# A change to a kernel

A Trainium2 kernel in raw Bass. Each change is traced through the code before it is run; then its result is given, and at the end why.

## The inputs

From the reference program:

~~~python
D_MODEL = 1024
BATCH = 1
SEQ = 512
DEPTH = 2
N_MIXERS = 2
PLE_DIM = 256
ATT_HEADS = 16
ATT_HEAD_DIM = 64
ATT_WIDTH = ATT_HEADS * ATT_HEAD_DIM
QUERY_BLOCK = 128
REC_HEADS = 8
REC_KEY_DIM = 128
REC_VAL_DIM = 128
REC_WIDTH = REC_HEADS * REC_KEY_DIM
REC_VWIDTH = REC_HEADS * REC_VAL_DIM
CHUNK = 64
N_ATT_LAYERS = (DEPTH + 1) // 2
N_REC_LAYERS = DEPTH // 2
EPS = 1e-6
DEPTH_2 = 1
GRID_W = 64
F32 = jnp.float32
HY_WIDTH = D_MODEL // 4
NA_HEAD_DIM = 64
NA_WIDTH = D_MODEL // 2
NA_HEADS = NA_WIDTH // NA_HEAD_DIM
POOL_WIDTH = D_MODEL // 4
POOL_WINDOWS = (2, 4, 8, 16)
POOL_GROUPS = len(POOL_WINDOWS)
POOL_GROUP_DIM = POOL_WIDTH // POOL_GROUPS
IN_WIDTH = 3 * HY_WIDTH + 3 * NA_WIDTH + POOL_WIDTH
SHORT_CONV = 3
FILTER_EMB = 33
FILTER_BANDS = (FILTER_EMB - 1) // 2
FILTER_HIDDEN = 64
DECAY_FAST = 0.3
DECAY_SLOW = 1.5
DECAY_TARGET = 1e-2
NA_KH_MAX = 8
NA_KW = 16
N_EXPERTS = 16
EC_CAPACITY = 2
EXPERT_FF = 2 * D_MODEL
_drawn_inputs = setup_inputs
def setup_inputs(seed=0):
    out = dict(first_inputs(seed))
    for name, value in second_inputs(seed + 1).items():
        if name != "x":
            out[name + "_2"] = value
    return out
def setup_inputs(seed=0):
    import zlib
    import numpy as np
    out = dict(_drawn_inputs(seed))
    spreads = {}
    factors = {'norm1_g_2': 3.758,
     'hy_short_b_2': 5.734,
     'hy_f_b1_2': 7.269,
     'hy_f_b2_2': 6.978,
     'hy_f_freq_2': 8.0,
     'na_rpb_2': 8.0,
     'mix_norm_g_2': 5.281,
     'norm2_g_2': 6.831,
     'final_g_2': 2.952}
    for name, (base, spread) in spreads.items():
        noise = np.random.default_rng([zlib.crc32(name.encode()), seed]).standard_normal(out[name].shape)
        drawn = base * np.exp(spread * noise) if base else spread * noise
        out[name] = __import__('jax').numpy.asarray(drawn.astype(out[name].dtype))
    for name, factor in factors.items():
        out[name] = (out[name] * factor).astype(out[name].dtype)
    return out
~~~

## The kernel

This version passes the check below. Parts that the changes do not touch are left out, as marked.

~~~python
from contextlib import ExitStack
import numpy as np
import concourse.bass as bass
from concourse import mybir
F32 = mybir.dt.float32
I32 = mybir.dt.int32
ALU = mybir.AluOpType
ACT = mybir.ActivationFunctionType
AX = mybir.AxisListType.X
P = 128
T = 512
TT = T // P
# ... lines 13 to 21 left out
NE = 16
CAP = 64
FF = 2048
PAIRS = NE // 2
# ... lines 26 to 32 left out
def constants():
# ... lines 34 to 36 left out
    causal[:, T - P:] = np.where(r[None, :] > r[:, None], NEG, 0.0)
# ... lines 38 to 40 left out
    def window(first_query, first_key, keys):
        query, key = first_query + col[:, None], first_key + np.arange(keys)[None, :]
        start = np.clip(query - 8, 0, GW - 16)
        return np.where((key >= start) & (key < start + 16), 0.0, NEG).astype(np.float32)
    window = np.concatenate([window(16, 8, 32), window(0, 0, 24), window(48, 40, 24)], axis=1)
    slots = np.broadcast_to(np.arange(1, CAP + 1, dtype=np.float32), (P, CAP))
    slot = (np.arange(P) % CAP + 1).astype(np.float32)[:, None]
# ... lines 48 to 50 left out
        half = 1 << level
# ... lines 52 to 76 left out
    return {"table": f(table), "masks": masks.reshape(P, -1), "dft": f(dft), "inverse": f(inverse), "filter_z": f(z),
# ... lines 78 to 120 left out
def psum_jobs():
# ... lines 122 to 180 left out
        for part in "abcd":
# ... lines 182 to 235 left out
    for i in range(TT):
        yield ("v2", i), "act"
    for j in range(2):
        for part in range(2):
            yield ("H", j, part), "dve"
    for i in range(TT):
        yield ("zt", i), "act"
    for j in range(2):
        for part in range(2):
            yield ("Z", j, part), "dve"
    yield from scores(0)
    for m in range(1, NH // 2 + 1):
        if m < NH // 2:
            yield ("q2", m), "act"
            yield ("k2", m), "dve"
        else:
            for n in range(2):
                yield ("pooled", n), "dve"
            for n in range(2):
                yield ("conv", n), "dve"
        for h in (2 * m - 2, 2 * m - 1):
            yield ("pt2", h, 0), "act"
            yield ("pt2", h, 1), "dve"
        if m < NH // 2:
            yield from scores(m)
        yield ("o2", m - 1), "dve"
    yield from out2(0, 0)
    yield ("stat",), "act"
    yield from out2(0, 1)
    for i in range(1, TT):
        yield from out2(i, 0)
        yield from rows(("u", 3, i - 1), "dve", "act")
        yield from out2(i, 1)
        yield ("router", i - 1), "dve"
    yield from rows(("u", 3, TT - 1), "dve", "act")
# ... lines 271 to 277 stand in the diff
EXPERT_SLABS = [(kind, e, r) for kind, e in EXPERT_ORDER for r in range(8 if kind == "up" else 4)
                if (kind, e, r) not in (("up", 0, LOOSE), ("down", 1, 3))]
SLAB_NUMBER = {name: n for n, name in enumerate(EXPERT_SLABS)}
FREED_EARLY = {}
for _kind, _e, _r in EXPERT_SLABS:
    if (_kind == "up" and _r < 6 and _r % 2 == 1) or (_kind == "down" and _r < 3):
        FREED_EARLY[_kind, _e, _r] = len(FREED_EARLY) + 1
def moe_jobs():
    def gathered(q):
        for half in range(2):
            yield ("xs", q, half), "dve"
        yield ("affs", q), "dve"
    def added(q, halves=(0, 1)):
        for i in range(TT):
            for half in halves:
                yield ("add", q, i, half), "dve"
    yield ("xs", 0, 0), "dve"
    yield ("xs", 0, 1), "dve"
    yield ("affs", 0), "dve"
# ... lines 297 to 303 stand in the diff
            if e % 2 == 1 and q + 1 < PAIRS:
                yield from gathered(q + 1)
            if e == 1:
                yield ("where", 0), "dve"
            for b in range(4):
# ... lines 309 to 318 stand in the diff
        yield from added(PAIRS - 1, (half,))
def two_blocks(nc, a, out):
    ctx = ExitStack()
    with ctx:
        def sb(name, cols, dt=F32, rows=P):
            return ctx.enter_context(nc.sbuf_tensor(name, [rows, cols], dt))
        def sem(name):
            return ctx.enter_context(nc.semaphore(name))
        arena = sb("arena", 49152)
        def cut(off, *dims, rows=P):
            n = int(np.prod(dims))
            v = arena[0:rows, off:off + n]
            if len(dims) == 2:
                return v.rearrange("p (a b) -> p a b", a=dims[0])
            if len(dims) == 3:
                return v.rearrange("p (a b c) -> p a b c", a=dims[0], b=dims[1])
            return v
        H = cut(0, TT, D)
        UT0, UT = cut(28672, KT, T), cut(12288, KT, T)
        tri = [0, 128, 384, 768]
        v0 = cut(32768, TT, D)
        U0 = cut(36864, TT, D)
        q0, k0 = [cut(40960 + T * n, T) for n in range(2)], [cut(41984 + T * n, T) for n in range(2)]
        key_bias, masked_bias = [cut(43008 + T * n, T) for n in range(2)], [cut(44032 + T * n, T) for n in range(2)]
        g0 = [cut(45056 + 512 * n, T) for n in range(2)]
        prob0 = [46080, 46080 + 1280]
        pt0 = [24576, 24576 + 1280]
        logf0 = [cut(46080 + T * n, T, rows=AH) for n in range(3)] + [cut(48640, T, rows=AH)]
        mixT = [cut(4096, KT, T), cut(16384, KT, T)]
        half_sums = [cut(36864 + 1024 * n, 4, 256) for n in range(4)]
        w_sums = [[cut(at + 512 * n, 4, P) for n in range(3)] for at in (27136, 8192)]
        first_c, sum_2, sum_3, sum_4 = [[cut(9728 + 512 * n + 256 * b, 256) for b in range(2)] for n in range(4)]
        hT2 = cut(28672, KT, T)
        i1_sums = [cut(36864 + 1024 * n, 4, 256) for n in range(4)]
        i1_weights = [cut(16384 + 2048 * n, 4, 512) for n in range(3)]
# ... lines 354 to 359 left out
        junk = cut(46080, D)
        pT = [cut(47104, 2, T), cut(38912, 2, T)]
        i1 = cut(28672, TT, D)
        q1, k1, b1 = [[cut(43008 + 1024 * n + T * s, T) for s in range(2)] for n in range(3)]
        expo = [cut(20480 + 3584 * n, 2, LEVELS, T // 2) for n in range(2)]
        kl1 = cut(8192, LEVELS, T // 2)
        masks = cut(9984, LEVELS, P).bitcast(I32)
        k1r = [cut(10880 + 256 * n, 2, P) for n in range(2)]
        sT1 = [cut(27648, TT, P), cut(28160, TT, P)]
        qd1, kd1 = cut(11776, T), cut(46080, T)
        kw1, st1 = cut(46592, 3, P), cut(46976, 3, P)
        onorm, osq1, gate1 = cut(47360, TT, P), cut(47872, TT, P), cut(48384, T)
        logf1, other1 = [cut(36864 + T * n, T) for n in range(2)], cut(37888, T)
        zc, fwout = cut(39936, T, rows=33), cut(40448, T, rows=64)
        sine_x, sine_r, sine_1, sine_2 = [cut(off, T, rows=64) for off in (40960, 41472, 41984, 39936)]
        decay, hs, fh = cut(32768, TT, T), cut(34816, TT, T), cut(47104, TT, T)
        hy = cut(28672, 6, T + 2)
        v2 = cut(32768, TT, T)
        q2 = [cut(36864 + 1024 * n, T) for n in range(2)]
        k2 = [cut(37376 + 1024 * n, T) for n in range(2)]
        raw2 = cut(38912, NH, 256)
        odd_sum = [cut(31760 + 256 * n, 256) for n in range(2)]
        zrow, tmp2 = cut(40960, TT, 256), cut(41984, TT, 256)
        tmpA, tmpB = cut(41984, T), cut(42496, T)
        praw, psum_t, pdiff, invc = cut(43008, 2, T), cut(44032, T + 16), cut(44560, 2, T), cut(45584, 2, T)
        bias2 = [43008, 43008 + 640]
        strip_at, strip_w, strip_key, strip_bias = (0, 192, 448, 704), (192, 256, 256, 192), (0, 64, 192, 320), (256, 0, 0, 448)
        prob2 = [16384, 16384 + 896]
        pt2 = [18176, 18176 + 1024]
        mixT2 = cut(8192, KT, T)
        sq_hy, sq_pool, sq_na = cut(40960, 2, T), cut(45584, 2, T), cut(47104, NH // 2, T)
        hn, hnT = cut(32768, TT, D), cut(36864, KT, T)
        loose_down, row_junk = cut(32768, 4, D), cut(45056, D)
        affT, scratchT, selT, posT = [cut(off, T, rows=NE) for off in (47104, 48640, 45568, 45056)]
# ... lines 394 to 400 stand in the diff
        yrow, ohT = cut(47616, D), cut(48640, T)
        rows_out, last_junk = cut(32768, TT, D), cut(44032, 512)
        WIN = 80
        tab = sb("tab", P + T + T + WIN + CAP + 1)
        hT[NE - 2] = tab[:, P:P + 1024].rearrange("p (a b) -> p a b", a=16)
        ident, causal, reset = tab[:, 0:P], tab[:, P:P + T], tab[:, P + T:P + 2 * T]
        window, slots = tab[:, P + 2 * T:P + 2 * T + WIN], tab[:, P + 2 * T + WIN:P + 2 * T + WIN + CAP]
        slot_of = tab[:, P + 2 * T + WIN + CAP:P + 2 * T + WIN + CAP + 1]
        cols = sb("cols", 93)
        pscale = cols[:, 91:93]
        gain_rows = cols[:, 83:91]
        gain_u = [cols[:, 0:8], cols[:, 8:16], cols[:, 16:24], cols[:, 24:32]]
        gain_mix = cols[:, 32:40]
        hyw = [cols[:, 40 + 6 * n:46 + 6 * n] for n in range(4)]
        skip = cols[:, 64:66]
        lb0, lb1 = cols[:, 66:74], cols[:, 74:82]
        rgain = cols[:, 82:83]
        small = sb("small", 352)
        ss, rstd = small[:, 0:12], small[:, 12:24]
        mx = small[:, 24:32]
        mx_last = small[:, 200:208]
        nmx = small[:, 32:40]
        rs = small[:, 40:48]
        rinv = small[:, 48:52]
        lw = [small[:, 52 + 8 * n:60 + 8 * n] for n in range(5)]
        eb1 = small[:, 92:96]
        aff = small[:, 96:160]
        pos = small[:, 284:348]
        rmax, rsumr = small[:, 224:228], small[:, 228:232]
        top8 = small[0:NE, 232:240]
        mean, root = small[:, 240:252], small[:, 252:264]
        minus_half, inv_256, inv_512 = small[:, 264:265], small[:, 265:266], small[:, 266:267]
        affs = [small[:, 267:271], small[:, 348:352]]
        tile_ss, tile_mean, tile_rstd, tile_tmp = [small[:, c:c + 12] for c in (272, 160, 172, 184)]
# ... lines 435 to 454 left out
        def slab(name, src, kt, n, at, after, follows=None):
# ... lines 456 to 465 left out
        def half_slabs(tag, w, places, after, c0=0, follows=None):
# ... lines 467 to 578 left out
        yh_ready = sem("yh_ready")
        hy_edges, poolw_zero = sem("hy_edges"), sem("pool_weights_zeroed")
        rt_in, rt_exp, rt_out = sem("router_shifted"), sem("router_exponentials"), sem("affinities_ready")
        poolw_loaded = sem("pool_weights_loaded")
        final_in = sem("final_rows")
        block = ctx.enter_context(nc.Block())
        @block.sync
        def _(sp):
            def load_x(i):
                sp.dma_start(H[:, i, :], a["x"][P * i:P * i + P, :]).then_inc(x_loaded[i], 16)
            load_x(0)
            for name, (src, kt, n, at, after, loaded) in slabs.items():
                if isinstance(after, int):
                    sp.wait_ge(h_done, after)
                elif after is not None:
                    sp.wait_ge(filled, nth(after))
                if name == ("bias",):
                    sp.wait_ge(scratch_written, 32 * NH)
                    for group in range(16):
                        half, r = divmod(group, 8)
                        rows = bass.AP(a["bias_rows"].tensor, 8 * 32 * RPB_ROWS * half + 32 * r,
                                       [[32 * RPB_ROWS, 8], [16 * 32 * RPB_ROWS, NH], [1, 256]])
                        sp.dma_start(raw2[8 * group:8 * group + 8, :, :], rows).then_inc(loaded, 16)
                    continue
                sp.dma_start(cut(at, kt, n), src).then_inc(loaded, 16)
                if name == ("v0", 0):
                    for i in range(1, TT):
                        load_x(i)
            def first_rows(tag, r):
                return a[tag][0][256 * (r // 2):256 * (r // 2) + 256, :].rearrange("(p k) n -> p k n", p=P)[:, r % 2]
            def expert_slab(n):
                kind, e, r = EXPERT_SLABS[n]
                if kind == "up" and e == 0:
                    runs = (1 + (r < 4), FF // (1 + (r < 4)))
                    return (runs[0], 2, runs[1]), [first_rows(tag, r).rearrange("p (b n) -> p b n", b=runs[0]) for tag in ("w_gate_2", "w_up_2")]
# ... lines 614 to 624 stand in the diff
                if n < LOOSE:
                    sp.wait_ge(w_read, n + 5)
                elif kind == "up" and r < 6:
                    sp.wait_ge(w_read, FREED_EARLY[kind, e, r | 1] + 8)
                elif kind == "up":
                    sp.wait_ge(ff_filled, 4 * e + 4)
                elif r < 3:
                    sp.wait_ge(w_read, FREED_EARLY[kind, e, r] + 8)
                else:
                    sp.wait_ge(moe_filled, moe.nth(("y", e)))
            for n in range(len(EXPERT_SLABS)):
                if n == 0:
                    sp.wait_ge(filled, nth(("k2", NH // 2 - 1)))
                elif n == 1:
                    sp.wait_ge(filled, nth(("conv", 1)))
                elif n == 2:
                    sp.wait_ge(hy_squared, 2)
                elif n == 3:
                    sp.wait_ge(filled, nth(("o2", NH // 2 - 1)))
                elif n == 4:
                    sp.dma_start(loose_down, a["w_down_2"][1][1536:2048, :].rearrange("(p k) n -> p k n", p=P)).then_inc(down_loaded, 16)
                    sp.wait_ge(filled, nth(("out2", 3, 1, 1)))
                elif n == 7:
                    gate_row, up_row = [first_rows(tag, LOOSE) for tag in ("w_gate_2", "w_up_2")]
                    sp.dma_start(loose[0], gate_row).then_inc(last_loaded[0], 16)
                    for half in range(2):
                        sp.dma_start(loose[1 + half], up_row[:, 1024 * half:1024 * half + 1024]).then_inc(last_loaded[0], 16)
                    sp.wait_ge(filled, nth(("router", TT - 1)))
                elif n >= WRING + 4:
                    slab_free(n - WRING)
                shape, src = expert_slab(n)
                dst = cut(wring[n % WRING], *shape)
                if n < WRING - 1:
                    for part in range(2):
# ... lines 659 to 848 left out
        def _(pe):
# ... lines 850 to 1331 left out
            for i in range(TT):
                mm = pe.transpose(bank[:, NE * i:NE * i + NE], posT[:, P * i:P * i + P], ident[0:NE, 0:NE])
            mm.then_inc(filled, 1)
            pe.wait_ge(by_act, led.total["act"])
            pe.wait_ge(by_dve, led.total["dve"])
            def expert_weights(n, *shape):
                extra = 1 + (n % WRING < 4 and n >= WRING)
                pe.wait_ge(w_loaded[n % WRING], 16 * (n // WRING + 1 + extra))
                return cut(wring[n % WRING], *shape)
            def moe_bank(name):
                if moe.reused(name):
                    pe.wait_ge(*moe.freed(name))
                return moe.bank(name)
            def gather_blocks(name, first, count):
                rows = H if name[1] < 2 else hn
                if name[1] == 2:
                    pe.wait_ge(rows_kept, 1)
                bank = moe_bank(name)
                for k in range(count):
                    kq, odd = divmod(first + k, 2)
                    for i in range(TT):
                        mm = pe.matmul(bank[:, P * k:P * k + P], rows[:, i, 256 * kq + odd:256 * kq + 256:2], ohp[:, i, :],
                                       start=(i == 0), stop=(i == TT - 1))
                mm.then_inc(moe_filled, 1)
            def gather_affinities(q):
                bank = moe_bank(("affs", q))
                for n in range(2):
                    e = 2 * q + n
                    for i in range(TT):
                        for part in range(2):
                            mm = pe.matmul(bank[64 * part:64 * part + 64, 2 * n:2 * n + 2], ohp[:, i, CAP * n:CAP * n + CAP],
                                           small[:, 96 + NE * i + e:177 + i:80 - (NE - 1) * i - e], start=(i == 0), stop=(i == TT - 1))
                mm.then_inc(moe_filled, 1)
            def gather(q):
                pe.wait_ge(picks_ready, q + 1)
# ... lines 1367 to 1376 stand in the diff
                                  ).then_inc(moe_filled, 1)
            def where(q):
                bank = moe_bank(("where", q))
                for n in range(2):
                    e = 2 * q + n
                    mm = pe.matmul(bank[64 * n:64 * n + 64, :], ident[0:NE, e:e + 1].broadcast_to([NE, 64]), posT,
                                   start=True, stop=True)
                mm.then_inc(moe_filled, 1)
            def down(e):
                bank = moe_bank(("y", e))
                for b in range(4):
                    pe.wait_ge(*moe.drained(("hT", e, b)))
                    if (e, b) == (1, 3):
                        pe.wait_ge(down_loaded, 16)
                        wd = loose_down
                    else:
                        wd = expert_weights(SLAB_NUMBER["down", e, b], 4, D)
                    for j in range(4):
                        for half in range(2):
                            mm = pe.matmul(bank[64 * half:64 * half + 64, :], hT[e][:, 4 * b + j, :],
                                           wd[:, j, 512 * half:512 * half + 512],
                                           start=(b == 0 and j == 0), stop=(b == 3 and j == 3))
                    if b < 3:
                        mm.then_inc(w_read, 1)
                mm.then_inc(moe_filled, 1)
            pe.wait_ge(picks_ready, 1)
            gather_blocks(("xs", 0, 0), 0, 2)
            pe.wait_ge(*moe.drained(("xs", 0, 0)))
            for k in range(KT):
                if k == LOOSE:
                    pe.wait_ge(last_loaded[0], 48)
                else:
                    wgu = expert_weights(SLAB_NUMBER["up", 0, k], 1 + (k < 4), 2, FF // (1 + (k < 4)))
                if k == 2:
                    gather_blocks(("xs", 0, 1), 2, 2)
                    gather_affinities(0)
                    pe.wait_ge(*moe.drained(("xs", 0, 1)))
                if k == 3:
                    gather_blocks(("xs", 0, 2), 4, 4)
                if k == 4:
                    pe.wait_ge(*moe.drained(("xs", 0, 2)))
                for f in range(4):
                    for part in range(2):
                        if k == LOOSE:
                            w = (loose[0][:, 512 * f:512 * f + 512] if part == 0
                                 else loose[1 + f // 2][:, 512 * (f % 2):512 * (f % 2) + 512])
                        else:
                            w = wgu[:, f // 2, part, 512 * (f % 2):512 * (f % 2) + 512] if k < 4 else wgu[:, 0, part, 512 * f:512 * f + 512]
                        mm = pe.matmul(banks[f][64 * part:64 * part + 64, :], xs[0][:, k, 0:CAP], w, start=(k == 0), stop=(k == KT - 1))
                    if k == KT - 1:
                        mm.then_inc(ff_filled, 1)
                    elif f == 3 or (f == 1 and k < 4):
                        mm.then_inc(w_read, 1)
            for e in range(NE):
                xe = xs[(e // 2) % 2]
                if e and e % 2 == 0:
                    pe.wait_ge(*moe.drained(("xs", e // 2, 1)))
                for kq in range(4 if e else 0):
                    wg = expert_weights(SLAB_NUMBER["up", e, 2 * kq], 2, FF)
                    wu = expert_weights(SLAB_NUMBER["up", e, 2 * kq + 1], 2, FF)
                    for kk in range(2):
                        k = 2 * kq + kk
                        for f in range(4):
                            if e >= 1 and k == 0:
                                pe.wait_ge(h_ready2, 4 * (e - 1) + f + 1)
                            for part, w in ((0, wg), (1, wu)):
                                mm = pe.matmul(banks[f][64 * part:64 * part + 64, :], xe[:, k, CAP * (e % 2):CAP * (e % 2) + CAP],
                                               w[:, kk, 512 * f:512 * f + 512], start=(k == 0), stop=(k == KT - 1))
                            if k == KT - 1:
# ... lines 1446 to 1455 stand in the diff
                if e == 1:
                    where(0)
                for b in range(4):
                    pe.wait_ge(h_ready2, 4 * e + b + 1)
                    bank = moe_bank(("hT", e, b))
                    for j in range(4):
                        mm = pe.transpose(bank[:, CAP * j:CAP * j + CAP], hrow[64:P, b, j::4], ident[64:P, 64:P])
# ... lines 1463 to 1472 stand in the diff
                for b in range(4):
                    part, late = divmod(b, 2)
                    slab_ = 2 * half + part
                    pe.wait_ge(*moe.drained(("hT", NE - 1, b)))
                    if late:
                        pe.wait_ge(last_loaded[slab_], 64 if slab_ == 0 else 16)
                    else:
                        wd = expert_weights(len(EXPERT_SLABS) - 4 + slab_, 8, 512)
                    for j in range(4):
                        for c in range(2):
                            mm = pe.matmul(bank[64 * c:64 * c + 64, 0:256], hT[NE - 1][:, 4 * b + j, :],
                                           wd[:, 4 * late + j, 256 * c:256 * c + 256],
                                           start=(b == 0 and j == 0), stop=(b == 3 and j == 3))
                mm.then_inc(moe_filled, 1)
                scatter(PAIRS - 1, (half,))
        @block.scalar
        def _(act):
            junk_free = []
            def y_squares(layer, i):
                for ready in junk_free:
                    act.wait_ge(*ready)
                act.wait_ge(*drained(("out", layer, 3, i) if i < 2 else ("out", layer, 4, i - 2)))
                act.activation(junk, y[layer][:, i, :], ACT.Square, scale=1.0 / 32.0, accum_out=tile_ss[:, 2 * i:2 * i + 1]
                               ).then_inc(y_squared, 1)
                junk_free[:] = [(y_squared, 4 * layer + i + 1)]
            h_total = [0]
            def h_squares(i, ready, dst=junk):
                act.wait_ge(*ready)
                if dst is row_junk and i:
                    act.wait_ge(h_squared, h_total[0])
                if dst is junk:
                    for free in junk_free:
                        act.wait_ge(*free)
                act.activation(dst, H[:, i, :], ACT.Square, scale=1.0 / 32.0,
# ... lines 1507 to 1716 left out
                for n in range(2):
                    copy(cut(pt2[n], T), ("pt2", 2 * m - 2 + n, 0))
                if m == NH // 2:
                    for n in range(2):
                        act.wait_ge(yh_ready, n + 1)
                        act.activation(mixT2[:, n, :], hy[:, n, 0:T], ACT.Identity, scale=gain_mix[:, n:n + 1]).then_inc(mix_scaled, 1)
                        act.activation(sq_hy[:, n, :], hy[:, n, 0:T], ACT.Square).then_inc(hy_squared, 1)
                act.wait_ge(filled, nth(("o2", m - 1)))
                act.wait_ge(prod_ready, 1)
                act.activation(token_order(sq_na[:, m - 1, :]), strip_major(led.bank(("o2", m - 1))[:, :]), ACT.Square
                               ).then_inc(na_squared, 1)
            copy(mean, ("stat",), src=lambda b: b[:, 0:12])
            for i in range(TT):
                h_squares(i, drained(("out2", i, 1, 1)), row_junk)
                copy(hnT[:, 4:8, P * i:P * i + P], ("u", 3, i, 1), src=lambda b: b[:, :].rearrange("p (k t) -> p k t", k=4))
            act.wait_ge(rt_in, 1)
            act.activation(aff, aff, ACT.Exp).then_inc(rt_exp, 1)
            def weighted(e):
                if e >= 2 and e % 2 == 0:
                    act.wait_ge(moe_filled, moe.nth(("add", e // 2 - 1, TT - 1, 1)))
                act.wait_ge(moe_filled, moe.nth(("y", e)))
                act.wait_ge(*moe.drained(("affs", e // 2)))
                slots = slice(64 * (e % 2), 64 * (e % 2) + 64)
                for half in range(2):
                    part = slice(64 * half, 64 * half + 64)
                    ins = act.activation(yrow[slots, 512 * half:512 * half + 512], moe.bank(("y", e))[part, :], ACT.Identity,
                                         scale=affs[(e // 2) % 2][part, 2 * (e % 2):2 * (e % 2) + 1])
                ins.then_inc(moe_act, 1)
            for e in range(NE):
                act.wait_ge(*moe.drained(("affs", e // 2)))
                for f in range(4):
                    act.wait_ge(ff_filled, 4 * e + f + 1)
                    if e or f >= 2:
                        act.wait_ge(h_ready2, 4 * e + f - 1)
# ... lines 1751 to 1757 stand in the diff
                    act.activation(hT[e][:, 4 * b:4 * b + 4, :], bank[:, 0:256].rearrange("p (j s) -> p j s", j=4), ACT.Identity
# ... lines 1759 to 1766 stand in the diff
                act.wait_ge(moe_filled, moe.nth(("y", NE - 1, half)))
                for c in range(2):
                    part, at = slice(64 * c, 64 * c + 64), 512 * half + 256 * c
                    ins = act.activation(yrow[64:P, at:at + 256], moe.bank(("y", NE - 1, half))[part, 0:256], ACT.Identity,
                                         scale=affs[(PAIRS - 1) % 2][part, 2:3])
                ins.then_inc(moe_act, 1)
                for i in range(TT):
                    act.wait_ge(*moe.drained(("add", PAIRS - 1, i, half)))
                    if half or i:
                        act.wait_ge(last_squared, TT * half + i)
                    act.activation(last_junk, H[:, i, 512 * half:512 * half + 512], ACT.Square, scale=1.0 / 32.0,
                                   accum_out=tile_ss[:, 2 * i + half:2 * i + half + 1]).then_inc(last_squared, 1)
            act.wait_ge(final_in, 1)
            for i in (2, 3):
                act.wait_ge(rows_gained, TT + i + 1)
                act.activation(rows_out[:, i, :], rows_out[:, i, :], ACT.Identity, scale=tile_rstd[:, i:i + 1]).then_inc(last_scaled, 1)
        @block.vector
        def _(dve):
            steps = [0]
            def step(ins):
                steps[0] += 1
                ins.then_inc(dve_step, 1)
                dve.wait_ge(dve_step, steps[0])
            tile_roots = [0]
            def tile_root(c, first, second):
                tile_roots[0] += 1
                r, m, t = tile_rstd[:, c:c + 1], tile_mean[:, c:c + 1], tile_tmp[:, c:c + 1]
                if second is None:
                    dve.tensor_scalar(m, first, EPS, None, ALU.add).then_inc(mean_set, 1)
                else:
                    dve.tensor_scalar(m, first, second, EPS, ALU.add, ALU.add).then_inc(mean_set, 1)
                dve.wait_ge(mean_set, tile_roots[0])
                dve.wait_ge(root_set, tile_roots[0])
                step(dve.scalar_tensor_tensor(t, r, m, r, ALU.mult, ALU.mult))
# ... lines 1801 to 2525 left out
            for r in range(CAP // 8):
# ... lines 2527 to 2535 left out
            def picks(q):
                dve.tensor_tensor(ohp.rearrange("p i (e s) -> p i e s", e=2),
                                  posv[:, :, 2 * q:2 * q + 2][:, :, :, None].broadcast_to([P, TT, 2, CAP]),
                                  slots[:, None, None, :].broadcast_to([P, TT, 2, CAP]), ALU.is_equal
# ... lines 2540 to 2542 left out
                bank = moe.bank(name)
                dve.tensor_tensor(xs[name[1] % 2][:, first:first + count, :],
                                  bank[:, 0:P * count].rearrange("p (k s) -> p k s", k=count),
                                  gain_rows[:, first:first + count][:, :, None].broadcast_to([P, count, P]),
                                  ALU.mult).then_inc(moe_dve, 1)
            def slot_affinities(q):
                if q >= 2:
                    dve.wait_ge(*moe.drained(("y", 2 * q - 3)))
                dve.wait_ge(moe_filled, moe.nth(("affs", q)))
                dve.tensor_copy(affs[q % 2], moe.bank(("affs", q))[:, 0:4]).then_inc(moe_dve, 1)
            def gathered(q):
                gathered_blocks(("xs", q, 0), 0, 4)
                gathered_blocks(("xs", q, 1), 4, 4)
                slot_affinities(q)
                if q + 1 < PAIRS:
                    picks(q + 1)
            def add_rows(q, i, half):
                dve.wait_ge(moe_filled, moe.nth(("add", q, i, half)))
                c = slice(512 * half, 512 * half + 512)
                dve.tensor_tensor(H[:, i, c], H[:, i, c], moe.bank(("add", q, i, half))[:, :], ALU.add).then_inc(moe_dve, 1)
            def place(q):
                dve.wait_ge(moe_filled, moe.nth(("where", q)))
                dve.tensor_scalar(ohT, moe.bank(("where", q))[:, :], slot_of, None, ALU.is_equal).then_inc(moe_dve, 1)
            picks(0)
            gathered_blocks(("xs", 0, 0), 0, 2)
            gathered_blocks(("xs", 0, 1), 2, 2)
            slot_affinities(0)
            gathered_blocks(("xs", 0, 2), 4, 4)
            picks(1)
            def keep_rows():
                dve.wait_ge(moe_filled, moe.nth(("y", 1)))
                for i in range(TT):
                    ins = dve.tensor_copy(hn[:, i, :], H[:, i, :])
                ins.then_inc(rows_kept, 1)
            for e in range(NE):
# ... lines 2578 to 2583 stand in the diff
                            add_rows(e // 2 - 1, f, half)
                    if e >= 1 and f == 0:
                        dve.wait_ge(moe_filled, moe.nth(("hT", e - 1, 3)))
                    dve.wait_ge(sil_ready, 4 * e + f + 1)
# ... lines 2588 to 2604 stand in the diff
                dve.wait_ge(*moe.drained(("add", PAIRS - 1, i, half)))
                dve.tensor_tensor(rows_out[:, i, c], H[:, i, c], row[:, c], ALU.mult).then_inc(rows_gained, 1)
            for i in range(TT):
                add_rows(PAIRS - 1, i, 0)
                gained(i, 0)
            for i in range(TT):
                add_rows(PAIRS - 1, i, 1)
            gained(0, 1)
            dve.wait_ge(last_squared, 2 * TT)
            m, r, t = tile_mean[:, 0:4], tile_rstd[:, 0:4], tile_tmp[:, 0:4]
            dve.scalar_tensor_tensor(m, tile_ss[:, 0:8:2], EPS, tile_ss[:, 1:8:2], ALU.add, ALU.add).then_inc(last_mean, 1)
            for i in range(1, TT):
                gained(i, 1)
            dve.wait_ge(last_mean, 1)
            dve.wait_ge(last_root, 1)
            step(dve.tensor_tensor(t, r, r, ALU.mult))
            step(dve.tensor_tensor(t, t, m, ALU.mult))
            step(dve.tensor_scalar(t, t, -0.5, 1.5, ALU.mult, ALU.add))
            step(dve.tensor_tensor(r, r, t, ALU.mult))
            dve.wait_ge(rows_gained, 2 * TT)
            for i in range(2):
                dve.tensor_scalar(rows_out[:, i, :], rows_out[:, i, :], r[:, i:i + 1], None, ALU.mult).then_inc(final_in, 1)
INPUTS = ["x", "p", "norm_post", "att_w_in", "att_b_f", "att_w_out", "rec_w_in", "rec_w_out",
          "ple_w_proj", "ple_w_gate", "w_in_2", "hy_f_w1_2", "hy_f_w2_2", "hy_f_wout_2", "na_rpb_2", "pool_w_2",
          "w_out_2", "w_router_2", "w_gate_2", "w_up_2", "w_down_2", "final_g_2"]
def kernel(**inputs):
    import concourse.bacc as bacc
    from concourse.bass_utils import run_bass_kernel_spmd
    v = {n: np.asarray(x) for n, x in inputs.items()}
    column = lambda x: x.reshape(-1, P).T
    arrays = {n: v[n] for n in INPUTS}
    arrays["x"] = v["x"][0]
    arrays["p"] = v["p"][:, 0].transpose(0, 2, 1)
    for n in ("att_w_in", "att_w_out", "rec_w_in", "rec_w_out", "w_in_2", "hy_f_w1_2", "hy_f_w2_2",
              "hy_f_wout_2", "pool_w_2", "w_out_2", "w_router_2", "w_gate_2", "w_up_2", "w_down_2"):
        arrays[n] = v[n][0]
    arrays["att_b_f"] = v["att_b_f"].reshape(AH, 1)
    arrays["na_rpb_2"] = np.pad(v["na_rpb_2"][..., ::-1, ::-1].reshape(-1), 64)
    arrays["filter_params"] = np.stack([v["hy_f_b1_2"][0], v["hy_f_b2_2"][0], v["hy_f_freq_2"][0]], axis=1)
    taps = v["hy_short_w_2"][0]
    parts = [v["norm_pre"][0], v["norm_pre"][1], v["norm1_g_2"][0], v["norm2_g_2"][0], v["mix_norm_g_2"][0],
             taps[0], taps[1], taps[2], v["hy_short_b_2"][0], v["hy_skip_2"][0], v["rec_lb"][0], v["rec_lb"][1]]
    packed = np.zeros((P, 93), np.float32)
    packed[:, 91:93] = column(v["pool_scale_2"][0])
    packed[:, 83:91] = v["norm2_g_2"][0].reshape(4, P, 2).transpose(1, 0, 2).reshape(P, 8)
# ... lines 2650 to 2655 stand in the diff
    for name, x in arrays.items():
        given[f"in_{name}"] = np.ascontiguousarray(x)
        a[name] = nc.dram_tensor(f"in_{name}", x.shape, mybir.dt.from_np(x.dtype), kind="ExternalInput").ap()
    a["forget_rows"] = nc.dram_tensor("forget_rows", (AH, T), F32, kind="Internal").ap()
    a["bias_rows"] = nc.dram_tensor("bias_rows", (NH, 2, 8, 32 * RPB_ROWS), F32, kind="Internal").ap()
    out = nc.dram_tensor("out", (T, D), F32, kind="ExternalOutput").ap()
    two_blocks(nc, a, out)
    r = run_bass_kernel_spmd(nc, [given], core_ids=[0])
    return r.results[0]["out"].reshape(1, T, D)
~~~

## The check

Each version is built for the chip and then run in the instruction-level simulator with its race detector on. The run must end, and the outputs must be finite and agree with the reference within bounds. A version can fail by a data race, a semaphore race, a deadlock, NaN or inf, wrong values, a read of memory that it has not written, or a refusal by the build. The simulator fills memory that was never written with NaN and refuses most reads of bytes that still belong to an earlier tile.

## Change 1, to the kernel above

~~~diff
--- before.py
+++ after.py
@@ -271,7 +271,7 @@
     yield ("router", TT - 1), "dve"
     yield ("aff",), "dve"
     yield ("slot",), "dve"
-LAST = NE - 4
+LAST = NE - 2
 EXPERT_ORDER = [(kind, e) for e in range(LAST) for kind in ("up", "down")]
 EXPERT_ORDER += [(kind, e) for kind in ("up", "down") for e in range(LAST, NE)]
 LOOSE = 6
@@ -297,7 +297,7 @@
     yield ("xs", 0, 2), "dve"
     for q in range(PAIRS):
         for e in (2 * q, 2 * q + 1):
-            if e % 2 == 0 and e < NE - 2:
+            if e % 2 == 0:
                 if q >= 1:
                     yield from added(q - 1)
                     yield ("where", q), "dve"
@@ -309,10 +309,6 @@
                 yield ("hT", e, b), "act"
             if e < LAST:
                 yield ("y", e), "act"
-    yield ("y", NE - 4), "act"
-    yield ("y", NE - 3), "act"
-    yield from added(PAIRS - 2)
-    yield ("where", PAIRS - 1), "dve"
     yield ("y", NE - 2), "act"
     for half in range(2):
         yield ("y", NE - 1, half), "act"
@@ -394,7 +390,7 @@
         loose = [cut(41984, FF), cut(44032, 1024), cut(46080, 1024)]
         wring = [12288, 4096, 28672, 16384, 20480, 24576, 8192, 36864]
         xs = [cut(40960 + 1024 * n, KT, P) for n in range(2)]
-        hT = [cut({NE - 3: 40960, NE - 1: 41984}.get(e, 43008), 16, CAP) for e in range(NE)]
+        hT = [cut(41984 if e == NE - 1 else 43008, 16, CAP) for e in range(NE)]
         sil = [cut(44032 + 512 * n, 512) for n in range(2)]
         hrow = cut(45056, 4, 512)
         ohp = cut(47104, TT, P)
@@ -614,11 +610,10 @@
                 if kind == "up":
                     w = a[("w_gate_2", "w_up_2")[r % 2]][e]
                     return (2, FF), w[256 * (r // 2):256 * (r // 2) + 256, :].rearrange("(p k) n -> p k n", p=P)
-                w = a["w_down_2"][e]
                 if e == NE - 1:
                     half, part = divmod(r, 2)
-                    return (8, 512), [w[512 * b:512 * b + 512, 512 * half:512 * half + 512].rearrange("(p k) n -> p k n", p=P)
-                                      for b in (2 * part, 2 * part + 1)]
+                    return (8, 512), [a["last_down"][half, b] for b in (2 * part, 2 * part + 1)]
+                w = a["w_down_2"][e]
                 return (4, D), w[512 * r:512 * r + 512, :].rearrange("(p k) n -> p k n", p=P)
             def slab_free(n):
                 kind, e, r = EXPERT_SLABS[n]
@@ -1367,10 +1362,10 @@
                 gather_blocks(("xs", q, 0), 0, 4)
                 gather_blocks(("xs", q, 1), 4, 4)
                 gather_affinities(q)
-            def scatter(q, halves=(0, 1)):
+            def scatter(q, halves=(0, 1), tiles=range(TT)):
                 pe.wait_ge(*moe.drained(("y", NE - 1, halves[0]) if q == PAIRS - 1 else ("y", 2 * q + 1)))
                 pe.wait_ge(*moe.drained(("where", q)))
-                for i in range(TT):
+                for i in tiles:
                     for half in halves:
                         bank = moe_bank(("add", q, i, half))
                         pe.matmul(bank[:, :], ohT[:, P * i:P * i + P], yrow[:, 512 * half:512 * half + 512], start=True, stop=True
@@ -1446,10 +1441,13 @@
                                 mm.then_inc(ff_filled, 1)
                     if kq < 3:
                         mm.then_inc(w_read, 1)
-                if e % 2 == 0 and e < NE - 2:
+                    if e == NE - 2:
+                        scatter(PAIRS - 2, tiles=(kq,))
+                if e % 2 == 0:
                     q = e // 2
+                    if 1 <= q < PAIRS - 1:
+                        scatter(q - 1)
                     if q >= 1:
-                        scatter(q - 1)
                         where(q)
                 if e % 2 == 1 and e < NE - 1:
                     gather(e // 2 + 1)
@@ -1463,10 +1461,6 @@
                     mm.then_inc(moe_filled, 1)
                 if e < LAST:
                     down(e)
-            down(NE - 4)
-            down(NE - 3)
-            scatter(PAIRS - 2)
-            where(PAIRS - 1)
             down(NE - 2)
             for half in range(2):
                 bank = moe_bank(("y", NE - 1, half))
@@ -1751,7 +1745,7 @@
                     act.activation(sil[f % 2][64:P, :], banks[f][0:64, :], ACT.Silu,
                                    scale=affs[(e // 2) % 2][0:64, 2 * (e % 2) + 1:2 * (e % 2) + 2]).then_inc(sil_ready, 1)
                 for b in range(4):
-                    if b == 0 and 1 <= e <= LAST:
+                    if b == 0 and 1 <= e < LAST:
                         act.wait_ge(moe_filled, moe.nth(("y", e - 1)))
                     act.wait_ge(moe_filled, moe.nth(("hT", e, b)))
                     bank = moe.bank(("hT", e, b))
@@ -1759,8 +1753,6 @@
                                    ).then_inc(moe_act, 1)
                 if e < LAST:
                     weighted(e)
-            weighted(NE - 4)
-            weighted(NE - 3)
             weighted(NE - 2)
             act.wait_ge(*moe.drained(("affs", PAIRS - 1)))
             for half in range(2):
@@ -2578,6 +2570,10 @@
                 dve.wait_ge(*moe.drained(("affs", e // 2)))
                 if e == 2:
                     dve.wait_ge(rows_kept, 1)
+                if e == NE - 2:
+                    for i in range(TT):
+                        for half in range(2):
+                            add_rows(PAIRS - 2, i, half)
                 for f in range(4):
                     if e >= 2 and e % 2 == 0 and e < NE - 2:
                         for half in range(2):
@@ -2588,17 +2584,13 @@
                     dve.scalar_tensor_tensor(hrow[64:P, f, :], banks[f][64:P, :],
                                              affs[(e // 2) % 2][64:P, 2 * (e % 2) + 1:2 * (e % 2) + 2],
                                              sil[f % 2][64:P, :], ALU.mult, ALU.mult).then_inc(h_ready2, 1)
-                if e % 2 == 0 and 0 < e < NE - 2:
+                if e % 2 == 0 and 0 < e:
                     place(e // 2)
                 if e % 2 == 1 and e < NE - 1:
                     gathered(e // 2 + 1)
                 if e == 1:
                     place(0)
                     keep_rows()
-            for i in range(TT):
-                for half in range(2):
-                    add_rows(PAIRS - 2, i, half)
-            place(PAIRS - 1)
             dve.wait_ge(dma_row, 48)
             def gained(i, half):
                 c = slice(512 * half, 512 * half + 512)
@@ -2650,6 +2642,7 @@
     packed[:, 0:82] = np.concatenate([column(x) for x in parts], axis=1)
     packed[:, 82] = v["rec_out_norm"][0]
     arrays["cols"] = packed
+    arrays["last_down"] = v["w_down_2"][0, NE - 1].reshape(4, P, 4, 2, 512).transpose(3, 0, 1, 2, 4)
     arrays.update(constants())
     nc = bacc.Bacc("TRN2", target_bir_lowering=False, num_devices=1)
     given, a = {}, {}
~~~

### Trace

1. The diff, hunk by hunk.
 - `LAST` goes from 12 to 14, so the slab order becomes up/down for e = 0..13, then up14, up15, down14, down15.
 - `moe_jobs`: e = 14 now yields `added(6)` and `where(7)`. The separate tail for y12, y13, add6 and where7 goes.
 - `hT[13]` moves from 40960 to 43008.
 - The down-15 source becomes the DRAM array `last_down`.
 - `scatter` takes `tiles`.
 - PE at e = 14 issues one scatter tile after each kq, then `where(7)`. The tail calls go.
 - ACT: the hT guard becomes `1 <= e < LAST`; the tail `weighted(12)` and `weighted(13)` go.
 - DVE: eight `add_rows(6, ..)` come before e = 14's f loop; `place(7)` follows that loop; the old tail goes.
 - Host: `last_down` is built.

2. Does the job list match PE issue order?
 - e = 12: jobs are added(5), where(6), hT12 x4, y12. PE: q = 6, `1 <= q < 7`, so scatter(5), where(6), transposes, `down(12)`.
 - e = 13: jobs are xs(7,0), xs(7,1), affs(7), hT13, y13. PE: gather(7), transposes, `down(13)`.
 - e = 14: jobs are add(6,0,0), add(6,0,1), ..., add(6,3,1), where(7), hT14. PE issues tile kq with both halves for kq = 0..3; q = 7 fails `q < PAIRS - 1`, so no second scatter; then where(7) and the transposes.
 - e = 15: hT15, then y14, y(15,0), added(7,(0,)), y(15,1), added(7,(1,)) on both sides.
 At e = 0 nothing is yielded or issued; at e = 2 it is scatter(0), where(1). The orders agree.

3. Does each drain order match?
 - DVE: xs7, xs7, affs7 close e = 13; then eight adds with i outer and half inner; `place(7)` after the f loop; then add(7, ..). This is the dve order of the list.
 - ACT: hT13, y13, hT14, hT15, y14, y15 halves. It matches, so the counts keep their meaning.

4. Could e = 14 deadlock? PE at k = 0 waits for `h_ready2` 4*13+f+1 = 53..56, all from e = 13, which DVE passes before the adds. After kq = 0, `scatter` waits for y13's drain and where(6)'s drain. `place(6)` ran at the end of e = 12. `weighted(13)` is in ACT's loop at e = 13 and needs y13 filled, issued by `down(13)` earlier on PE, and affs(6). ACT's earlier `weighted(12)` needs add(5,3,1), issued by PE at e = 12.
 Bank reuse among the eight adds needs DVE drains. DVE sits in the adds, having needed only affs(7), its own drain. Gather(7) needs `picks_ready` 8, given by `picks(7)` in `gathered(6)` at e = 11. DVE's first h of e = 14 waits for `sil_ready` 57; ACT needs `ff_filled` 57, which PE posts in kq = 3, before tile 3. At that point PE has waited only on adds for tiles 0..2, and DVE serves those without needing ff. Tile 3 and where(7) then follow. No cycle is found.

5. Are the FF accumulations disturbed by matmuls between kq steps? By the Trainium skill's PSUM page, a first matmul clears the bits of its whole bank on the 32-partition quadrants it writes. `banks[0..3]` are open, while scatter writes `moe_bank` banks. The moe allocation is left out, yet `gather_blocks(("xs", 0, 1), ..)` already runs at k = 2 of expert 0 with all four FF groups open, then affs and xs(0,2). The moe job banks rotate; the list order of step 2 is what selects them. For another moe bank to alias an FF bank, the other moe jobs of later experts would also have to use it while DVE/ACT still read `banks[f]`. The exact range is not printed; the existing use points to a disjoint set.

6. `yrow`: `weighted(13)` writes partitions 64..127; scatter(5) had to finish first, which `weighted(12)` waited for on the same ACT queue. `weighted(14)` writes 0..63 after `moe.nth(("add", 6, 3, 1))`, so all reads by scatter(6) are complete. Matmuls complete in program order, so y(15,half) filled also lies after scatter(6).
 `ohT`: `place(7)` waits for where(7), issued after tile 3. Scatter(6) has then finished reading the old `ohT`. Scatter(7) waits for where(7) drained. Closed.

7. `hT[13]` at 43008..44031 follows `hT[12]`. At e = 13 the guard `1 <= e < 14` waits for y12, so `down(12)` has read it. `hT[14]` is in `tab`, columns 128..1151, another buffer, so dropping its wait is harmless. `hT[15]` at 41984..43007 covers `xs[1]`, last read by up15; hT(15,0) is a transpose after those matmuls, and ACT waits for it. Its neighbour 43008 is untouched. `xs[0]` is no longer overwritten. All three buffers hold 16*64 = 1024 words.

8. Affinities: affs(7) writes `affs[1]`, after y(11) drained by `2*q - 3` = 11. `affs[0]` serves e = 12, 13 and nothing replaces it. The removed tail took no other wait with it except those inside `weighted`, which still runs inside the loop.

9. Slab ring. There are 16*12 - 2 = 190 slabs before and after, so down15 stays at 186..189, slots 2, 3, 4, 5, and `w_loaded` counts by n are unchanged. Expert 0 raises `w_read` 8+2+1 = 11 against 3 early entries: offset 8 holds. Each later up gives 3 and each down 3, in the new PE order, the same as `EXPERT_SLABS`. The last freed index is 189-8 = 181, up15 r7, by `ff_filled` 64. The `y` wait for down r = 3 is asked only for e up to 13. up14 r4..7 take the slots of down13 r0..3, whose reads precede up14 on PE; no circular load.

10. `last_down`: `reshape(4, P, 4, 2, 512)` makes row 512b+4p+k and column 512*half+n; the transpose gives (half, b, p, k, n). Index [half, b] yields [128, 4, 512], equal in values and shape to the old `(p k) n -> p k n` view. The name enters `arrays` before the loop that makes `a`. The DMA call that consumes the list is left out; it receives two sources of the same shape. b = 2*part and 2*part+1 match `wd[:, 4 * late + j, ..]` on PE.

11. `H`: DVE alone adds, each pair's adds waiting on scatter matmuls that PE issues after `moe.drained(("where", q))`, which covers the earlier adds; gathers for q >= 2 read `hn`. `rows_out` covers `hn` at 32768, written only after add(7,0,0), which follows gather(7) on PE. The load of the final row is left out; the named events near it only move earlier in PE order.

12. Weighing: no order mismatch, cycle or overlap was found. The riskiest new access is the scatter(6) read of `yrow` and `ohT` inside up14, closed by `moe.drained(("y", 13))` and `moe.drained(("where", 6))`, with rewrites held by the add(6,3,1) and where(7) waits. Remaining doubt lies in the unseen bank table and loads. The forecast is that it passes.

Verdict before the run: it passes the check (chance of passing: 90 in 100).

### Result

The version passed the check. It also gave the right result on a Trainium2 chip.

## Why change 1 passed

A near version deadlocked:

~~~text
DeadlockException: Deadlock detected!
simulate(): machine quiescent with 7 timeline(s) still parked — deadlock:
  Core 0: DVE waits for PE, PE waits for DVE.
  Core 0: DVE is stuck at I-11441 (EventSemaphore, just before kernel.py:2583): moe_filled (Sem158) is 162 and must be >= 163. PE I-7205 (Matmult, kernel.py:1459) would add 1, but comes 4 instructions after I-7201, where PE is stuck; 14 more instructions would add to it.
[cut]
~~~

From that version to this one:

~~~diff
--- before.py
+++ after.py
@@ -1448,4 +1448,5 @@
                     if 1 <= q < PAIRS - 1:
                         scatter(q - 1)
+                    if q >= 1:
                         where(q)
                 if e % 2 == 1 and e < NE - 1:
~~~

The easiest place to break was `where(7)`. The new `if 1 <= q < PAIRS - 1:` must stop `scatter(q - 1)` at e = 14, because `scatter(PAIRS - 2, tiles=(kq,))` has already sent those adds. `where(q)` must still run. The separate `if q >= 1:` ensures it.

The rule comes from the code: `moe.nth` waits count jobs, so PE must raise `moe_filled` once per listed job. Through e = 13 the list holds 150 jobs; the eight adds of pair 6 end at 158, `("where", 7)` is 159, and hT14 is 160 to 163.

The near version lacked only `if q >= 1:`, leaving `where(q)` under the narrower test. Its list still held the job, so the four hT14 increments ended at 162. The message shows exactly that: 162, needed 163, which is `moe.nth(("hT", e - 1, 3))` at e = 15. PE's next increment is the transpose group of hT15. PE is stuck four instructions before it, likely on `pe.wait_ge(h_ready2, 4 * e + b + 1)` = 61, which DVE can raise only after its own wait. In this version PE issues the job, the count reaches 163, and both go on. The near version on a chip: not run.

The trace in hindsight. The forecast was right. Step 2 decided it: it matched the list to PE's issue order, with `where(7)` issued once after the four tiles and the second scatter skipped. Step 4 added that DVE can serve the early adds without `ff_filled`.

Step 7 is false in "dropping its wait": with `LAST` at 12 the old guard `1 <= e <= LAST` had no wait at e = 14 either, and the change only adds the one at e = 13. That `hT[14]` needs none is true.

Step 8 is false in "took no other wait with it except those inside `weighted`": the removed tails also held the waits of `down`, `scatter`, `where`, `add_rows` and `place`. Those calls moved into the loops.

Step 9 is false in "each down 3": down15 raises `w_read` zero times. Nothing needs those entries, since the last freed index is 181.

Step 5 rested on the left-out bank table, and step 10 on the left-out DMA call. The passing run and the chip's right result settle both for this input.

To carry over. When one call in a branch is moved ahead and the branch's condition narrowed, check that every other call there still runs on each trip, and recount the shared semaphore against the job list through the last trip.
